# A change to a kernel

A Trainium2 kernel in Tile. Each change is traced through the code before it is run; then its result is given, and at the end why.

## The inputs

From the reference program:

~~~python
D_MODEL = 1024
BATCH = 1
SEQ = 2048
DEPTH = 2
N_MIXERS = 2
N_ATTN_LAYERS = (DEPTH + 1) // 2
N_POOL_LAYERS = DEPTH // 2
N_HEADS = 16
QK_NOPE_DIM = 64
QK_ROPE_DIM = 32
V_HEAD_DIM = 64
Q_LORA_RANK = 256
KV_LORA_RANK = 128
ROPE_THETA = 10000.0
Q_BLOCK = 128
POOL_WINDOWS = (2, 4, 8, 16)
N_POOL_GROUPS = 4
POOL_GROUP_DIM = D_MODEL // N_POOL_GROUPS
N_EXPERT_GROUPS = 8
EXPERTS_PER_GROUP = 8
N_EXPERTS = N_EXPERT_GROUPS * EXPERTS_PER_GROUP
TOP_K_IN_GROUP = 2
D_EXPERT = 256
EXPERT_BLOCK = 128
DEEPNORM_ALPHA = (2 * DEPTH) ** 0.25
DEEPNORM_BETA = (8 * DEPTH) ** -0.25
LN_EPS = 1e-5
RMS_EPS = 1e-6
kernel_name = 'mla_pool_hier_moe_deepnorm'
_drawn_inputs = setup_inputs
def setup_inputs(seed: int = 0) -> dict:
    key = jax.random.key(seed)
    ks = jax.random.split(key, 24)
    f32 = jnp.float32
    nrm = lambda k, shape, s: jax.random.normal(k, shape, f32) * s
    LAT = Q_LORA_RANK + KV_LORA_RANK + QK_ROPE_DIM
    return {
        'x': jax.random.normal(ks[0], (BATCH, SEQ, D_MODEL), f32),
        'positions': (jnp.arange(SEQ, dtype=jnp.int32)[None, :]
                      + jax.random.randint(ks[1], (BATCH, 1), 0, 4096, dtype=jnp.int32)),
        'ln_g': 1.0 + nrm(ks[2], (DEPTH, 2, D_MODEL), 0.02),
        'ln_b': nrm(ks[3], (DEPTH, 2, D_MODEL), 0.02),
        'mla_w_in': nrm(ks[4], (N_ATTN_LAYERS, D_MODEL, LAT), D_MODEL ** -0.5),
        'mla_q_norm': 1.0 + nrm(ks[5], (N_ATTN_LAYERS, Q_LORA_RANK), 0.02),
        'mla_w_uq': nrm(ks[6], (N_ATTN_LAYERS, Q_LORA_RANK, N_HEADS * (QK_NOPE_DIM + QK_ROPE_DIM)), Q_LORA_RANK ** -0.5),
        'mla_kv_norm': 1.0 + nrm(ks[7], (N_ATTN_LAYERS, KV_LORA_RANK), 0.02),
        'mla_w_ukv': nrm(ks[8], (N_ATTN_LAYERS, KV_LORA_RANK, N_HEADS * (QK_NOPE_DIM + V_HEAD_DIM)), KV_LORA_RANK ** -0.5),
        'mla_w_o': nrm(ks[9], (N_ATTN_LAYERS, N_HEADS * V_HEAD_DIM, D_MODEL), (N_HEADS * V_HEAD_DIM) ** -0.5 * DEEPNORM_BETA),
        'pool_w': nrm(ks[10], (N_POOL_LAYERS, N_POOL_GROUPS, POOL_GROUP_DIM, POOL_GROUP_DIM), POOL_GROUP_DIM ** -0.5 * DEEPNORM_BETA),
        'pool_b': nrm(ks[11], (N_POOL_LAYERS, D_MODEL), 0.02),
        'pool_scale': 1.0 + nrm(ks[12], (N_POOL_LAYERS, D_MODEL), 0.1),
        'moe_w_grp': nrm(ks[13], (DEPTH, D_MODEL, N_EXPERT_GROUPS), D_MODEL ** -0.5),
        'moe_b_grp': nrm(ks[14], (DEPTH, N_EXPERT_GROUPS), 0.01),
        'moe_w_exp': nrm(ks[15], (DEPTH, D_MODEL, N_EXPERTS), D_MODEL ** -0.5),
        'moe_b_exp': nrm(ks[16], (DEPTH, N_EXPERTS), 0.01),
        'moe_w1': nrm(ks[17], (DEPTH, N_EXPERTS, D_MODEL, D_EXPERT), D_MODEL ** -0.5),
        'moe_w3': nrm(ks[18], (DEPTH, N_EXPERTS, D_MODEL, D_EXPERT), D_MODEL ** -0.5),
        'moe_w2': nrm(ks[19], (DEPTH, N_EXPERTS, D_EXPERT, D_MODEL), D_EXPERT ** -0.5 * DEEPNORM_BETA),
    }
def setup_inputs(seed=0):
    import zlib
    import numpy as np
    out = dict(_drawn_inputs(seed))
    spreads = {}
    factors = {'mla_q_norm': 8.0,
     'mla_kv_norm': 8.0,
     'pool_b': 3.723,
     'moe_b_grp': 7.327,
     'moe_b_exp': 26.989}
    for name, (base, spread) in spreads.items():
        noise = np.random.default_rng([zlib.crc32(name.encode()), seed]).standard_normal(out[name].shape)
        drawn = base * np.exp(spread * noise) if base else spread * noise
        out[name] = __import__('jax').numpy.asarray(drawn.astype(out[name].dtype))
    for name, factor in factors.items():
        out[name] = (out[name] * factor).astype(out[name].dtype)
    return out
~~~

## The kernel

This version passes the check below. Parts that the changes do not touch are left out, as marked.

~~~python
import math
from contextlib import ExitStack
import numpy as np
import concourse.bass as bass
import concourse.tile as tile
from concourse import mybir
F32 = mybir.dt.float32
F32R = mybir.dt.float32r
BF16 = mybir.dt.bfloat16
I32 = mybir.dt.int32
U32 = mybir.dt.uint32
AF = mybir.ActivationFunctionType
ALU = mybir.AluOpType
AX = mybir.AxisListType
PSUM = bass.MemoryType.PSUM
DRAM = bass.MemoryType.DRAM
P = 128
S = 2048
D = 1024
NT = S // P
ND = D // P
NE = 64
NP = NE // 2
HP = P // 2
NFLEX = 3
# ... lines 26 to 31 stand in the diff
NF = F // P
EMPTY = 1.0e6
H = 16
DN = 64
DR = 32
DV = 64
QL = 256
KL = 128
LAT = QL + KL + DR
DQ = DN + DR
TB = 512
NB = S // TB
SCALE = DQ ** -0.5
# ... lines 45 to 49 left out
class Consts:
    pass
def make_consts(tc, pool):
    nc = tc.nc
    c = Consts()
    c.ident = pool.tile([P, P], F32, name="ident")
    nc.gpsimd.memset(c.ident, 1.0)
    nc.gpsimd.affine_select(c.ident, c.ident, pattern=[[-1, P]], compare_op=ALU.is_equal, fill=0.0,
                            base=0, channel_multiplier=1)
    c.ones = pool.tile([P, P], F32, name="ones")
    nc.gpsimd.memset(c.ones, 1.0)
# ... lines 61 to 63 left out
    nc.gpsimd.affine_select(c.trib, c.onesb, pattern=[[1, P]], compare_op=ALU.is_gt, fill=0.0,
                            base=0, channel_multiplier=-1)
    c.triinc = pool.tile([P, P], F32, name="triinc")
    nc.gpsimd.affine_select(c.triinc, c.ones, pattern=[[1, P]], compare_op=ALU.is_ge, fill=0.0,
                            base=0, channel_multiplier=-1)
    c.fold = pool.tile([P, P], F32, name="fold")
    nc.gpsimd.affine_select(c.fold[:, 0:HP], c.ones[:, 0:HP], pattern=[[-1, HP]], compare_op=ALU.is_equal, fill=0.0,
                            base=0, channel_multiplier=1)
    nc.gpsimd.affine_select(c.fold[:, HP:], c.ones[:, HP:], pattern=[[1, HP]], compare_op=ALU.is_equal, fill=0.0,
                            base=HP + 1 - P - HP, channel_multiplier=1)
    c.iotai = pool.tile([P, P], I32, name="iotai")
    nc.gpsimd.iota(c.iotai, pattern=[[1, P]], base=0, channel_multiplier=0)
# ... lines 76 to 78 left out
    nc.gpsimd.iota(c.toki, pattern=[[P, NT]], base=1, channel_multiplier=1)
# ... lines 80 to 95 left out
    for _ in range(n):
        yield
def split(nc, hi, lo, src, lo_engine=None):
    nc.scalar.copy(hi, src)
    (lo_engine or nc.vector).tensor_tensor(lo, src, hi.bitcast(F32), op=ALU.subtract)
# ... lines 101 to 111 left out
def rope_tables(tc, pool, w, positions, invf, rsign):
    nc = tc.nc
    g, v = nc.gpsimd, nc.vector
    cos_all = pool.tile([P, S], F32, name="cos")
    sin_all = pool.tile([P, S], F32, name="sin")
    fr = pool.tile([P, 2], F32, name="fr")
    nc.scalar.dma_start(fr[:, 0:1], invf)
    nc.scalar.dma_start(fr[:, 1:2], rsign)
    def block(b):
        sl = slice(b * TB, (b + 1) * TB)
        cos, sin = cos_all[:, sl], sin_all[:, sl]
        pi = w.tile([P, TB], I32, name="posi", bufs=1)
        nc.scalar.dma_start(pi, positions[sl].partition_broadcast(P))
        ang = w.tile([P, TB], F32, name="ang", bufs=1)
        g.tensor_scalar(ang, pi, fr[:, 0:1], 0.0, op0=ALU.mult, op1=ALU.add)
        k = w.tile([P, TB], F32, name="turns", bufs=1)
        magic = 12582912.0
        g.tensor_scalar(k, ang, 1.0 / TWO_PI, magic, op0=ALU.mult, op1=ALU.add)
        g.tensor_scalar(k, k, -magic, 1.0, op0=ALU.add, op1=ALU.mult)
        yield
        c1 = 6.28125
        c2 = float(np.float32(round((TWO_PI - c1) * 2 ** 21) / 2 ** 21))
        c3 = TWO_PI - c1 - c2
        for cc in (c1, c2, c3):
            v.scalar_tensor_tensor(ang, k, -cc, ang, op0=ALU.mult, op1=ALU.add)
        yield
        v.tensor_scalar(k, ang, PI_LO, -PI_LO, op0=ALU.min, op1=ALU.max)
        v.tensor_scalar(cos, ang, math.pi / 2, None, op0=ALU.add)
        v.tensor_scalar(ang, cos, math.pi, -TWO_PI, op0=ALU.is_gt, op1=ALU.mult)
        g.tensor_tensor(ang, cos, ang, op=ALU.add)
        yield
        v.tensor_scalar(ang, ang, PI_LO, -PI_LO, op0=ALU.min, op1=ALU.max)
        yield
        nc.scalar.activation(sin, k, AF.Sin)
        nc.scalar.activation(cos, ang, AF.Sin)
        yield
# ... lines 148 to 161 stand in the diff
            nc.sync.dma_start(xr[t], I["xT"][:, t * P:t * P + 256].rearrange("(k p) t -> p k t", p=P))
        def wtiles(pool, shape, nm):
            return [pool.tile(shape, F32R, name=nm + s, bufs=1) for s in "HL"]
        def wsplit(wt, ap, lo_engine=None, width=1024):
            for i in range(wt[0].shape[1]):
                for j in range(0, wt[0].shape[2], width):
                    n = min(width, wt[0].shape[2] - j)
                    raw = pa.tile([P, 1024], F32, name="wraw", bufs=3)
                    nc.sync.dma_start(raw[:, :n], ap[i * P:(i + 1) * P, j:j + n])
                    yield
                    split(nc, wt[0][:, i, j:j + n], wt[1][:, i, j:j + n], raw[:, :n], lo_engine)
        win = wtiles(pa, [P, ND, LAT], "win")
        wuq = wtiles(p1, [P, QL // P, H * DQ], "wuq")
        wkv = wtiles(p1, [P, 1, H * (DN + DV)], "wkv")
# ... lines 176 to 182 stand in the diff
            if t % 2 == 0 and t not in xr:
                load_x(t)
            yield from wait_stages(4)
            xH = pa.tile([P, ND, P], F32R, name="xH")
            xL = pa.tile([P, ND, P], F32R, name="xL")
            src = xr[t - t % 2][:, :, (t % 2) * P:(t % 2 + 1) * P]
            for h in range(2):
                hs = slice(4 * h, 4 * h + 4)
                split(nc, xH[:, hs], xL[:, hs], src[:, hs])
                yield
            pl = psa.tile([P, LAT], F32, name="pl")
            for k in range(ND):
                for n, (a, w) in enumerate(((xH, win[0]), (xL, win[0]), (xH, win[1]))):
                    nc.tensor.matmul(pl, a[:, k, :], w[:, k, :], start=(k == 0 and n == 0), stop=(k == ND - 1 and n == 2))
                if k % 2:
                    yield
            sq = pa.tile([P, QL], F32, name="sq", bufs=1)
            ss = pa.tile([P, 2], F32, name="ss")
            nc.scalar.activation(sq, pl[:, 0:QL], AF.Square, accum_out=ss[:, 0:1])
            nc.scalar.activation(sq[:, 0:KL], pl[:, QL:QL + KL], AF.Square, accum_out=ss[:, 1:2])
            yield
            rs = pa.tile([P, 2], F32, name="rs")
            for i, n in enumerate((QL, KL)):
                nc.vector.tensor_scalar(rs[:, i:i + 1], ss[:, i:i + 1], 1.0 / n, RMS_EPS, op0=ALU.mult, op1=ALU.add)
                rsqrt(nc, pa, rs[:, i:i + 1])
            yield
            ln = pa.tile([P, LAT], F32, name="ln")
            nc.vector.tensor_scalar(ln[:, QL:QL + KL], pl[:, QL:QL + KL], rs[:, 1:2], None, op0=ALU.mult)
            nc.vector.tensor_copy(ln[:, QL + KL:], pl[:, QL + KL:])
            nc.scalar.activation(ln[:, 0:QL], pl[:, 0:QL], AF.Copy, scale=rs[:, 0:1])
            yield
            if tt == 0:
                cc[b] = (p2.tile([P, 3, TB], F32R, name="cH"), p2.tile([P, 3, TB], F32R, name="cL"),
                         p2.tile([DR, TB], F32, name="kr", bufs=1))
            cH, cL, kr = cc[b]
            pc = psa.tile([P, 4, P], F32, name="pc")
            for i in range(3):
                nc.tensor.transpose(pc[:, i, :], ln[:, i * P:(i + 1) * P], c.ident)
            nc.tensor.transpose(pc[:DR, 3, :], ln[:, QL + KL:], c.ident)
            yield
            sl = slice(tt * P, (tt + 1) * P)
            for i in range(3):
                nc.scalar.activation(cH[:, i, sl], pc[:, i, :], AF.Copy, scale=gq[:, i:i + 1])
# ... lines 226 to 230 left out
        def proj(b, col, w, ks, c0):
            cH, cL, kr = cc[b]
            pt = ps.tile([P, TB], F32, name="pt", bufs=4)
# ... lines 234 to 260 left out
        def key(b, tb, i):
            pt = proj(b, i, wkv, 1, 2)
            yield
            yield from halves(pt, K[:, 2 * i:2 * i + 2, :, tb].rearrange("s h d t -> (h d) s t"))
        def query(b, tb, i):
            pt = proj(b, i, wuq, 2, 0)
            yield
            yield from halves(pt, QN[:, 2 * i:2 * i + 2, :, tb].rearrange("s h d t -> (h d) s t"))
        def query_rope(b, tb, i):
            pt = proj(b, H // 2 + i, wuq, 2, 0)
            yield
            y = p2.tile([P, TB], F32, name="qy")
            yield from rope(y, pt, P, tb)
            yield from halves(y, QR[:, 4 * i:4 * i + 4, :, tb].rearrange("s h d t -> (h d) s t"))
        def value(b, tb, tt):
            cH, cL, kr = cc[b]
            v = p2.tile([P, H * DV], F32, name="v")
            sl = slice(tt * P, (tt + 1) * P)
            pvs = []
            for j in range(2):
                pv = ps.tile([P, TB], F32, name="pt", bufs=4)
                pvs.append(pv)
                cs = slice(H * DN + j * TB, H * DN + (j + 1) * TB)
                for n, (a, w) in enumerate(((cH, wkv[0]), (cL, wkv[0]), (cH, wkv[1]))):
                    nc.tensor.matmul(pv, a[:, 2, sl], w[:, 0, cs], start=(n == 0), stop=(n == 2))
            yield
            nc.scalar.copy(v[:, 0:TB], pvs[0])
            nc.vector.tensor_copy(v[:, TB:], pvs[1])
            t0 = b * TB + tt * P
            nc.sync.dma_start(V[t0:t0 + P, :], v)
        def jobs(b):
            tb = slice(b * TB, (b + 1) * TB)
            a = (b, tb)
# ... lines 294 to 300 left out
        def at(slot, g):
            starts.setdefault(slot, []).append(g)
        load_x(0)
        at(0, wsplit(win, I["w_in"]))
        for t in range(4):
            at(4 + 4 * t, latents(t))
        at(10, wsplit(wkv, I["w_ukv"]))
        at(14, wsplit(wuq, I["w_uq"]))
        base = 4 + 4 * 3 + 17
        per = 27
        for b in range(NB):
            at(max(0, base + b * per - 10), rope_block(b))
            for i, j in enumerate(jobs(b)):
                at(base + b * per + i, j)
# ... lines 315 to 320 stand in the diff
        nc = tc.nc
        self.tc, self.nc, self.c = tc, nc, c
        self.work, self.psum = work, psum
        self.wr = pool.tile([P, ND, NG + NE], F32, name="wr")
        nc.sync.dma_start(self.wr[:, :, 0:NG], w_grp.rearrange("(k p) g -> p k g", p=P))
        nc.sync.dma_start(self.wr[:, :, NG:], w_exp.rearrange("(k p) g -> p k g", p=P))
        self.br = pool.tile([P, NG + NE], F32, name="br")
        nc.scalar.dma_start(self.br[:, 0:NG], b_grp.partition_broadcast(P))
        nc.scalar.dma_start(self.br[:, NG:], b_exp.partition_broadcast(P))
        self.ohsum = pool.tile([P, NE], BF16, name=f"ohsum{tag}")
        nc.gpsimd.memset(self.ohsum, 0.0)
        self.exp_ = pool.tile([P, NT, 2], F32, name=f"rexp{tag}")
        self.pos = pool.tile([P, NT, 2], F32, name=f"rpos{tag}")
        self.val = pool.tile([P, NT, 2, 2], F32, name=f"rval{tag}")
        for k in range(2):
            nc.gpsimd.tensor_scalar(self.val[:, :, k, 0], c.tok1, 1.0, float(k * S), op0=ALU.mult, op1=ALU.add)
        self.ptab = psum1.tile([P, 2, NE], F32, name="ptab")
    def tile(self, t, xT):
        nc, c, w = self.nc, self.c, self.work
        pl = self.psum.tile([P, NG + NE], F32, name="plog")
        for k in range(ND):
            nc.tensor.matmul(pl, xT(k), self.wr[:, k, :], start=(k == 0), stop=(k == ND - 1))
        yield
        lg = w.tile([P, NG + NE], F32, name="lg", bufs=4)
        nc.vector.tensor_tensor(lg, pl, self.br, op=ALU.add)
# ... lines 346 to 357 left out
        nc.scalar.activation(ge, lg[:, 0:NG], AF.Exp, bias=ngm, accum_out=gs)
        yield
        tmp = w.tile([P, NJ, NG], F32, name="esel", bufs=4)
        nc.vector.tensor_tensor(tmp, lg[:, NG:].rearrange("p (g j) -> p j g", g=NG),
                                goh.unsqueeze(1).broadcast_to([P, NJ, NG]), op=ALU.mult)
        es = w.tile([P, NJ], F32, name="es", bufs=4)
        nc.vector.tensor_reduce(es, tmp, axis=AX.X, op=ALU.add)
# ... lines 365 to 378 left out
        ps = w.tile([P, 1], F32, name="ps", bufs=4)
        nc.scalar.activation(pe, em[:, 0:2], AF.Exp, bias=nem, accum_out=ps)
        den = w.tile([P, 1], F32, name="den", bufs=4)
        nc.vector.tensor_tensor(den, ps, gs, op=ALU.mult)
# ... lines 383 to 397 left out
        nc.vector.tensor_tensor(rk, oh, pr.unsqueeze(1).broadcast_to([P, 2, NE]), op=ALU.mult)
        nc.vector.tensor_reduce(self.pos[:, t, :], rk, axis=AX.X, op=ALU.add)
        yield
        for k in range(2):
# ... lines 402 to 404 left out
            nc.vector.tensor_tensor(ov, oh[:, k, :].unsqueeze(1).broadcast_to([P, 2, NE]),
                                    self.val[:, t, k, :].unsqueeze(2).broadcast_to([P, 2, NE]), op=ALU.mult)
            nc.tensor.matmul(self.ptab, ohp, ov, start=(t == 0 and k == 0), stop=(t == NT - 1 and k == 1))
    def finish(self, pool, tag):
        nc, c, w = self.nc, self.c, self.work
        tab = w.tile([P, 2, NE], F32, name="ftab", bufs=1)
        nc.vector.tensor_copy(tab, self.ptab)
        pf = self.psum.tile([P, 2, NP], F32, name="plog")
        nc.tensor.matmul(pf, c.fold, tab[:, :, NP:], start=True, stop=True)
        fb = w.tile([P, 2, NP], F32, name="ffb", bufs=1)
        nc.vector.tensor_copy(fb, pf)
        sh, own = slice(HP, P), slice(0, HP)
        for v in range(2):
            nc.vector.scalar_tensor_tensor(fb[sh, v, :], tab[sh, 0, 0:NP], 0.5, fb[sh, v, :], op0=ALU.is_lt, op1=ALU.mult)
        self.gate = pool.tile([P, NE], F32, name=f"gate{tag}")
        nc.vector.tensor_copy(self.gate[:, 0:NP], tab[:, 1, 0:NP])
        nc.vector.tensor_copy(self.gate[own, NP:], fb[sh, 1, :])
        nc.vector.tensor_copy(self.gate[sh, NP:], fb[own, 1, :])
        val = w.tile([P, 2, NP], F32, name="fval", bufs=1)
        nc.gpsimd.memset(val, 0.0)
        nc.vector.tensor_copy(val[own, 0, :], tab[own, 0, 0:NP])
        nc.vector.tensor_tensor(val[sh, 0, :], tab[sh, 0, 0:NP], fb[sh, 0, :], op=ALU.add)
        nc.vector.tensor_copy(val[own, 1, :], fb[own, 0, :])
        self.isrc, self.idst = slot_rows(nc, w, pool, val.rearrange("p a b -> p (a b)"), NE, tag)
def slot_rows(nc, w, pool, val, n, tag):
# ... lines 430 to 432 left out
    nc.vector.tensor_scalar(em, v, 0.5, EMPTY, op0=ALU.is_lt, op1=ALU.mult)
    d = w.tile([P, n], F32, name="srd", bufs=1)
    nc.vector.scalar_tensor_tensor(d, v, -1.0, em, op0=ALU.add, op1=ALU.add)
    hi = w.tile([P, n], F32, name="srh", bufs=1)
    nc.vector.tensor_scalar(hi, d, S - 0.5, float(-S), op0=ALU.is_gt, op1=ALU.mult)
    s = w.tile([P, n], F32, name="srs", bufs=1)
    nc.vector.tensor_tensor(s, d, hi, op=ALU.add)
    idst = pool.tile([P, n], I32, name=f"idst{tag}")
    nc.vector.tensor_copy(idst, d)
# ... lines 442 to 605 stand in the diff
        nc.vector.tensor_scalar(nm, total[:, 0:1], total[:, 1:2], -1.0 / D, op0=ALU.add, op1=ALU.mult)
    else:
        nc.vector.tensor_scalar(nm, total, -1.0 / D, None, op0=ALU.mult)
    yield
    sq = w.tile([P, D], BF16, name="lnsq", bufs=1)
    rs = w.tile([P, 1], F32, name="lnrs", bufs=4)
    nc.scalar.activation(sq, z, AF.Square, bias=nm, accum_out=rs)
    yield
    nc.vector.tensor_scalar(rs, rs, 1.0 / D, LN_EPS, op0=ALU.mult, op1=ALU.add)
    rsqrt(nc, w, rs)
    nb = w.tile([P, 1], F32, name="lnnb", bufs=4)
    nc.vector.tensor_tensor(nb, nm, rs, op=ALU.mult)
    yield
    nc.scalar.activation(z, z, AF.Identity, bias=nb, scale=rs)
class Norm:
    def __init__(self, tc, pool, work, g, b, tag):
        nc = tc.nc
        self.nc, self.work = nc, work
        self.g = pool.tile([P, D], F32, name=f"lng{tag}")
        self.b = pool.tile([P, D], F32, name=f"lnb{tag}")
        nc.scalar.dma_start(self.g, g.partition_broadcast(P))
        nc.scalar.dma_start(self.b, b.partition_broadcast(P))
    def __call__(self, dst, z, total):
        nc = self.nc
        yield from normalize(nc, self.work, z, total)
# ... lines 631 to 634 left out
def transposed(nc, c, ps, work, x, out):
    xT = work.tile([P, ND, P], F32, name="rxT")
    out.append(xT)
    for half in range(2):
        pt = ps.tile([P, 4, P], F32, name="rpt", bufs=2)
        for j in range(4):
            k = half * 4 + j
            nc.tensor.transpose(pt[:, j, :], x[:, k * P:(k + 1) * P], c.ident)
        yield
        nc.scalar.copy(xT[:, half * 4:half * 4 + 4, :], pt)
class OutWeights:
    def __init__(self, tc, I, pool):
        self.nc, self.w_o = tc.nc, I["w_o"]
        self.parts = [self.pair(pool, k) for k in range(NWO)]
# ... lines 649 to 651 left out
    def fill(self, k, raw):
        self.nc.sync.dma_start(raw, self.w_o[k * P:(k + 1) * P, :])
        split(self.nc, *self.parts[k], raw)
def output_projection(tc, c, I, wo, OT, X1, rt_pool, prefetch):
    nc = tc.nc
    with ExitStack() as ctx:
        p1 = ctx.enter_context(tc.tile_pool(name="op1", bufs=1, reuse_waits="tile"))
        ps = ctx.enter_context(tc.tile_pool(name="op_ps", bufs=2, space=PSUM, reuse_waits="tile"))
        ps1 = ctx.enter_context(tc.tile_pool(name="op_ps1", bufs=1, space=PSUM, reuse_waits="tile"))
        w = ctx.enter_context(tc.tile_pool(name="op2", bufs=2, reuse_waits="tile"))
        for k in range(NWO, ND):
            wo.parts.append(wo.pair(p1, k))
            wo.fill(k, w.tile([P, D], F32, name="z", bufs=4))
        rt = Router(tc, c, rt_pool, w, ps, ps1, I["w_grp"][0], I["b_grp"][0], I["w_exp"][0], I["b_exp"][0], "0")
        norm = Norm(tc, p1, w, I["ln_g"][0, 0], I["ln_b"][0, 0], "00")
        def token_tile(t):
# ... lines 668 to 692 left out
            yield from rt.tile(t, lambda k: xT[0][:, k, :])
# ... lines 694 to 712 left out
class PoolMixer:
    def __init__(self, tc, c, I, pool):
        self.tc, self.c, self.I = tc, c, I
        self.band = [pool.tile([P, 4, P], F32, name=f"band{i}") for i in range(3)]
        self.pw = pool.tile([P, 4, 2, F], F32, name="pw")
        self.ag = pool.tile([P, D], F32, name="ag")
        self.gcol = pool.tile([P, ND], F32, name="gcol")
        self.cpair = pool.tile([P, D], F32R, name="cpair")
        self.csel = pool.tile([P, P], F32R, name="csel")
    def build(self, row, square):
        nc, c, I = self.tc.nc, self.c, self.I
# ... lines 724 to 728 left out
        for g, win in enumerate((2, 4, 8, 16)):
            yield
            first, same, before = (b[:, g, :] for b in self.band)
            nc.gpsimd.affine_select(same, c.ones, pattern=[[1, P]], compare_op=ALU.is_ge, fill=0.0,
                                    base=0, channel_multiplier=-1)
            nc.gpsimd.affine_select(same, same, pattern=[[-1, P]], compare_op=ALU.is_gt, fill=0.0,
                                    base=win, channel_multiplier=1)
# ... lines 736 to 742 left out
            nc.gpsimd.affine_select(before, before, pattern=[[-1, P]], compare_op=ALU.is_gt, fill=0.0,
                                    base=win - P, channel_multiplier=1)
# ... lines 745 to 764 left out
def pool_layer(tc, c, I, mixer, X1, Y, X3, rt_pool, prefetch):
    nc = tc.nc
    with ExitStack() as ctx:
        p1 = ctx.enter_context(tc.tile_pool(name="pl1", bufs=1, reuse_waits="tile"))
        ps = ctx.enter_context(tc.tile_pool(name="pl_ps", bufs=2, space=PSUM, reuse_waits="tile"))
        ps1 = ctx.enter_context(tc.tile_pool(name="pl_ps1", bufs=1, space=PSUM, reuse_waits="tile"))
        w = ctx.enter_context(tc.tile_pool(name="pl2", bufs=2, reuse_waits="tile"))
# ... lines 772 to 774 left out
        def token_tile(t):
# ... lines 776 to 785 left out
            for half in range(2):
                pt = ps1.tile([P, 4, P], F32, name="rpt", bufs=2)
                for j in range(4):
                    k = half * 4 + j
                    ks = slice(k * P, (k + 1) * P)
# ... lines 791 to 828 left out
class Moe:
    def __init__(self, tc, c, X, Y, w1, w3, w2, wpool, tag):
        self.tc, self.nc, self.c = tc, tc.nc, c
        self.X, self.Y = X, Y
        self.w1, self.w3, self.w2 = w1, w3, w2
        self.wpool, self.tag = wpool, tag
        self.ahead = 3
        self.w, self.scat = {}, []
# ... lines 837 to 868 left out
            pt = self.psum.tile([P, 4, P], F32, name="pt", bufs=2)
# ... lines 870 to 876 left out
        pt = self.psum.tile([P, ND, HP], F32, name="ptb", bufs=1)
# ... lines 878 to 896 left out
    def turn_h(self, h, which=0):
        nc = self.nc
        pt = self.psum.tile([P, NF, P], F32, name="pt2", bufs=1)
# ... lines 900 to 913 left out
            py = self.psum.tile([P, 512], F32, name="py", bufs=2)
# ... lines 915 to 926 left out
    def main(self, rt, pool, psum, aside=None):
# ... lines 928 to 939 left out
        for i in range(NE + 1):
            p, side = i // 2, i % 2
# ... lines 942 to 970 left out
    def counts(self):
# ... lines 972 to 991 left out
        nc.vector.tensor_reduce(ov, cmp, axis=AX.X, op=ALU.add)
# ... lines 993 to 997 left out
        member, after = col("member", NE), col("after", NE)
        nc.vector.tensor_scalar(member, c.iota[:NE, 0:NE], cum[:, 0:1], None, op0=ALU.is_ge)
        nc.vector.tensor_scalar(after, c.iota[:NE, 0:NE], cum[:, 1:2], None, op0=ALU.is_ge)
        nc.vector.tensor_tensor(member, member, after, op=ALU.subtract)
# ... lines 1002 to 1028 left out
    def table(self, expert, first, tag):
# ... lines 1030 to 1032 left out
        vs = pool.tile([P, NT * 2, 2], F32, name="vs", bufs=1)
# ... lines 1034 to 1037 left out
        pt = self.psum.tile([P, NF, P], F32, name="pt2", bufs=1)
# ... lines 1039 to 1048 left out
    def overflow(self):
# ... lines 1050 to 1052 left out
        with tc.If(n > 0):
# ... lines 1054 to 1058 left out
            for j in range(NFLEX + 1):
                if j < NFLEX:
                    h = self.up(xT.pop(j), 0, w[j][0], self.flex[j][0])
# ... lines 1062 to 1064 left out
                if j > 0:
                    self.scatter(self.down(hT.pop(j - 1), w[j - 1][1]), self.flex[j - 1][2])
# ... lines 1067 to 1069 left out
        with tc.For_i(0, n):
# ... lines 1071 to 1074 left out
            nc.vector.tensor_tensor(jm, self.bl, joh.unsqueeze(1).broadcast_to([P, 2, NE]), op=ALU.mult)
            eb = pool.tile([P, 2], F32, name="eb", bufs=1)
            nc.vector.tensor_reduce(eb, jm, axis=AX.X, op=ALU.add)
# ... lines 1078 to 1085 left out
def program(tc, I, out):
    nc = tc.nc
    with ExitStack() as ctx:
        dp = ctx.enter_context(tc.tile_pool(name="dram", bufs=1, space=DRAM))
        cp = ctx.enter_context(tc.tile_pool(name="consts", bufs=1, reuse_waits="tile"))
        X1 = dp.tile([S, D], F32, name="X1")
        X3 = dp.tile([S, D], F32, name="X3")
        Y = [dp.tile([2 * S, D], F32, name=f"Y{i}") for i in range(2)]
        QN = dp.tile([2, H, DN, S], F32, name="QN")
        QR = dp.tile([2, H, DR, S], F32, name="QR")
        K = dp.tile([2, H, DN, S], F32, name="K")
        KR = dp.tile([2, DR, S], F32, name="KR")
        V = dp.tile([S, H * DV], F32, name="V")
# ... lines 1099 to 1109 stand in the diff
            with tc.tile_pool(name="mp", bufs=2, reuse_waits="tile") as mp, tc.tile_pool(name="mps", bufs=2, space=PSUM, reuse_waits="tile") as mps:
                aside = mixer and mixer.build(lambda: mp.tile([P, D], F32, name="y", bufs=2),
                                              lambda: mp.tile([P, P], F32, name="ohv", bufs=2))
                moe[i].main(rt, mp, mps, aside)
                moe[i].overflow()
        rt = output_projection(tc, c, I, wo, OT, X1, rp, moe[0].prefetch())
        wos.close()
        with tc.tile_pool(name="mix", bufs=1, reuse_waits="tile") as mix:
            mixer = PoolMixer(tc, c, I, mix)
            experts(0, rt, mixer)
            rt = pool_layer(tc, c, I, mixer, X1, Y[0], X3, rp, moe[1].prefetch())
        experts(1, rt)
        with tc.tile_pool(name="fin1", bufs=1, reuse_waits="tile") as p1, tc.tile_pool(name="fin2", bufs=3, reuse_waits="tile") as w:
            norm = Norm(tc, p1, w, I["ln_g"][1, 1], I["ln_b"][1, 1], "11")
            def token_tile(t):
                sl = slice(t * P, (t + 1) * P)
                z = []
                yield from residual(nc, w, X3, Y[1], sl, z)
                o = w.tile([P, D], F32, name="fo")
                yield from norm(o, *z)
                nc.sync.dma_start(out[sl, :], o)
            run_slots({t: [token_tile(t)] for t in range(NT)})
def kernel(**inputs):
    import concourse.bacc as bacc
    from concourse.bass_utils import run_bass_kernel_spmd
    a = {k: np.asarray(v) for k, v in inputs.items()}
    w_in = a["mla_w_in"][0]
    w_uq = a["mla_w_uq"][0].reshape(QL, H, DQ)
    w_ukv = a["mla_w_ukv"][0].reshape(KL, H, DN + DV)
    rot = w_uq[:, :, DN:]
    freq = np.power(np.float32(10000.0), -np.arange(0, DR, 2, dtype=np.float32) / np.float32(DR))
    arrays = {
        "xT": a["x"][0].T,
        "x": a["x"][0],
        "positions": a["positions"][0],
        "invf": np.tile(freq, P // (DR // 2))[:, None],
        "rsign": np.tile(np.repeat(np.float32([-1, 1]), DR // 2), P // DR)[:, None],
        "w_in": w_in,
        "w_uq": np.concatenate([w_uq[:, :, :DN].reshape(QL, -1), rot.reshape(QL, -1)], axis=1),
        "w_ukv": np.concatenate([w_ukv[:, :, :DN].reshape(KL, -1), w_ukv[:, :, DN:].reshape(KL, -1)], axis=1),
# ... lines 1150 to 1167 left out
    I = {k[3:-5]: nc.dram_tensor(k, v.shape, mybir.dt.from_np(v.dtype), kind="ExternalInput").ap()
# ... lines 1169 to 1174 left out
~~~

## The check

Each version is built for the chip and then run in the instruction-level simulator with its race detector on. The run must end, and the outputs must be finite and agree with the reference within bounds. A version can fail by a data race, a semaphore race, a deadlock, NaN or inf, wrong values, a read of memory that it has not written, or a refusal by the build. The simulator fills memory that was never written with NaN and refuses most reads of bytes that still belong to an earlier tile. Tile gives a tile its slot at its first write; tiles of one tag take their slots in the order in which the code first writes them, while other ready work may be reordered; a deadlock over slots is found when the kernel is built.

## Change 1, to the kernel above

~~~diff
--- before.py
+++ after.py
@@ -26,6 +26,7 @@
 FLEX_AT = (12, 24, 36)
 FAR = 8192
 NWO = 5
+LATE = 60
 NG = 8
 NJ = 8
 F = 256
@@ -148,14 +149,14 @@
         g.tensor_scalar(sin, sin, fr[:, 1:2], 0.0, op0=ALU.mult, op1=ALU.add)
     return cos_all, sin_all, block
 SWAP = [(i + DR // 2) % DR for i in range(DR)]
-def projections(tc, c, I, QN, QR, K, KR, V):
+def projections(tc, c, I, QN, QR, K, KR, V, after):
     nc = tc.nc
-    with ExitStack() as ctx:
-        pa = ctx.enter_context(tc.tile_pool(name="pj0", bufs=2, reuse_waits="tile"))
-        p1 = ctx.enter_context(tc.tile_pool(name="pj1", bufs=1, reuse_waits="tile"))
-        p2 = ctx.enter_context(tc.tile_pool(name="pj2", bufs=2, reuse_waits="tile"))
-        psa = ctx.enter_context(tc.tile_pool(name="pj_ps0", bufs=2, space=PSUM, reuse_waits="tile"))
-        ps = ctx.enter_context(tc.tile_pool(name="pj_ps", bufs=2, space=PSUM, reuse_waits="tile"))
+    with ExitStack() as ctx, ExitStack() as ctxa:
+        pa = ctxa.enter_context(tc.tile_pool(name="pj0", bufs=2, reuse_waits="tile"))
+        psa = ctxa.enter_context(tc.tile_pool(name="pj_ps0", bufs=2, space=PSUM, reuse_waits="tile"))
+        p1 = ctx.enter_context(tc.tile_pool(name="pj1", bufs=1, side="right", reuse_waits="tile"))
+        p2 = ctx.enter_context(tc.tile_pool(name="pj2", bufs=2, side="right", reuse_waits="tile"))
+        ps = ctx.enter_context(tc.tile_pool(name="pj_ps", bufs=2, side="right", space=PSUM, reuse_waits="tile"))
         xr = {}
         def load_x(t):
             xr[t] = pa.tile([P, ND, 256], F32, name="xr")
@@ -176,7 +177,7 @@
         gq = p1.tile([P, 3], F32, name="gq")
         nc.scalar.dma_start(gq[:, 0:2], I["q_norm"].rearrange("(k p) -> p k", p=P))
         nc.scalar.dma_start(gq[:, 2:3], I["kv_norm"].rearrange("(k p) -> p k", p=P))
-        cos, sin, rope_block = rope_tables(tc, p1, p2, I["positions"], I["invf"], I["rsign"])
+        cos, sin, rope_block = rope_tables(tc, p1, pa, I["positions"], I["invf"], I["rsign"])
         cc = {}
         def latents(t):
             b, tt = divmod(t, TB // P)
@@ -315,6 +316,12 @@
             if b + 1 < NB:
                 for i in range(4):
                     at(base + b * per - 11 + 7 * i, latents(4 * b + 4 + i))
+        def behind():
+            ctxa.close()
+            for i, _ in enumerate(after()):
+                if i % 2:
+                    yield
+        at(base + 3 * per + LATE, behind())
         run_slots(starts)
 class Router:
     def __init__(self, tc, c, pool, work, psum, psum1, w_grp, b_grp, w_exp, b_exp, tag):
@@ -442,164 +449,184 @@
     isrc = pool.tile([P, n], I32, name=f"isrc{tag}")
     nc.vector.tensor_copy(isrc, s)
     return isrc, idst
-def attention(tc, c, QN, QR, K, KR, V, M, OT, wo):
-    nc = tc.nc
-    with ExitStack() as ctx:
-        p0 = ctx.enter_context(tc.tile_pool(name="at0", bufs=1, reuse_waits="tile"))
-        pq = ctx.enter_context(tc.tile_pool(name="atq", bufs=2, reuse_waits="tile"))
-        p1 = ctx.enter_context(tc.tile_pool(name="at1", bufs=1, reuse_waits="tile"))
-        p2 = ctx.enter_context(tc.tile_pool(name="at2", bufs=2, reuse_waits="tile"))
-        psm = ctx.enter_context(tc.tile_pool(name="at_psm", bufs=2, space=PSUM, reuse_waits="tile"))
-        pso = ctx.enter_context(tc.tile_pool(name="at_pso", bufs=2, space=PSUM, reuse_waits="tile"))
-        ps = ctx.enter_context(tc.tile_pool(name="at_ps", bufs=2, space=PSUM, reuse_waits="tile"))
-        identb = p0.tile([P, P], BF16, name="identb")
-        nc.vector.tensor_copy(identb, c.ident)
-        maskb = p0.tile([P, P], BF16, name="maskb")
-        nc.gpsimd.memset(maskb, 0.0)
-        nc.gpsimd.affine_select(maskb, maskb, pattern=[[-1, P]], compare_op=ALU.is_ge, fill=-1.0e30,
+class Attention:
+    def __init__(self, tc, c, QN, QR, K, KR, V, M, OT):
+        self.tc, self.nc, self.c = tc, tc.nc, c
+        self.QN, self.QR, self.K, self.KR, self.V, self.M, self.OT = QN, QR, K, KR, V, M, OT
+        self.kt, self.vs, self.qs, self.ready, self.live = {}, {}, {}, set(), {}
+        self.order = [(hp, b) for hp in range(H // 2) for b in range(NB)]
+        self.ctx = ExitStack()
+        self.maxima_of_all = self.all_maxima()
+    def pool(self, name, bufs, **kw):
+        return self.ctx.enter_context(self.tc.tile_pool(name=name, bufs=bufs, reuse_waits="tile", **kw))
+    def begin(self):
+        nc, c = self.nc, self.c
+        self.p0 = p0 = self.pool("at0", 1)
+        self.pq = self.pool("atq", 2)
+        self.psm = self.pool("at_psm", 2, space=PSUM)
+        self.identb = p0.tile([P, P], BF16, name="identb")
+        nc.vector.tensor_copy(self.identb, c.ident)
+        self.maskb = p0.tile([P, P], BF16, name="maskb")
+        nc.gpsimd.memset(self.maskb, 0.0)
+        nc.gpsimd.affine_select(self.maskb, self.maskb, pattern=[[-1, P]], compare_op=ALU.is_ge, fill=-1.0e30,
                                 base=0, channel_multiplier=1)
-        maskt = p0.tile([P, P], BF16, name="maskt")
-        nc.gpsimd.memset(maskt, 0.0)
-        nc.gpsimd.affine_select(maskt, maskt, pattern=[[1, P]], compare_op=ALU.is_ge, fill=-1.0e30,
+        self.maskt = p0.tile([P, P], BF16, name="maskt")
+        nc.gpsimd.memset(self.maskt, 0.0)
+        nc.gpsimd.affine_select(self.maskt, self.maskt, pattern=[[1, P]], compare_op=ALU.is_ge, fill=-1.0e30,
                                 base=0, channel_multiplier=-1)
-        kt = [(p0, p1)[i // 2].tile([DQ + 1, 2, S], F32R, name=f"k{i}") for i in range(4)]
-        for i in range(4):
-            nc.vector.memset(kt[i][DQ:DQ + 1, 0].bitcast(F32), 1.0)
-        vs, qs, ready = {}, {}, set()
-        def load_pair(hp, b):
-            tb = slice(b * TB, (b + 1) * TB)
-            if b == 0:
-                vs[hp] = pq.tile([P, NT, P], F32, name="vt")
-            for h in (2 * hp, 2 * hp + 1):
-                nc.sync.dma_start(kt[h % 4][0:DN, :, tb].bitcast(F32), K[:, h, :, tb].rearrange("s d t -> d s t"))
-                if h < 4:
-                    nc.sync.dma_start(kt[h][DN:DQ, :, tb].bitcast(F32), KR[:, :, tb].rearrange("s d t -> d s t"))
-            nc.sync.dma_start(vs[hp][:, 4 * b:4 * b + 4, :],
-                              V[tb, hp * P:(hp + 1) * P].rearrange("(t p) d -> p t d", p=P))
-        def load_queries(hp, b):
-            tb = slice(b * TB, (b + 1) * TB)
-            q = pq.tile([DQ + 1, 2, 2, TB], F32R, name="q", bufs=4)
-            qs[hp, b] = q
+        self.new_keys(p0, 0, 1)
+        self.load_queries(0, 0)
+        for b in range(NB - 1):
+            self.load_pair(0, b)
+            yield
+            for _ in range(8 * (b + 1) + 1):
+                next(self.maxima_of_all)
+                yield
+    def new_keys(self, pool, *heads):
+        for h in heads:
+            self.kt[h] = pool.tile([DQ + 1, 2, S], F32R, name=f"k{h}")
+            self.nc.vector.memset(self.kt[h][DQ:DQ + 1, 0].bitcast(F32), 1.0)
+    def load_pair(self, hp, b):
+        nc = self.nc
+        tb = slice(b * TB, (b + 1) * TB)
+        if b == 0:
+            self.vs[hp] = self.pq.tile([P, NT, P], F32, name="vt")
+        for h in (2 * hp, 2 * hp + 1):
+            kt = self.kt[h % 4]
+            nc.sync.dma_start(kt[0:DN, :, tb].bitcast(F32), self.K[:, h, :, tb].rearrange("s d t -> d s t"))
+            if h < 4:
+                nc.sync.dma_start(kt[DN:DQ, :, tb].bitcast(F32), self.KR[:, :, tb].rearrange("s d t -> d s t"))
+        nc.sync.dma_start(self.vs[hp][:, 4 * b:4 * b + 4, :],
+                          self.V[tb, hp * P:(hp + 1) * P].rearrange("(t p) d -> p t d", p=P))
+    def load_queries(self, hp, b):
+        nc = self.nc
+        tb = slice(b * TB, (b + 1) * TB)
+        self.qs[hp, b] = q = self.pq.tile([DQ + 1, 2, 2, TB], F32R, name="q", bufs=4)
+        for j in range(2):
+            nc.sync.dma_start(q[0:DN, j].bitcast(F32), self.QN[:, 2 * hp + j, :, tb].rearrange("s d t -> d s t"))
+            nc.sync.dma_start(q[DN:DQ, j].bitcast(F32), self.QR[:, 2 * hp + j, :, tb].rearrange("s d t -> d s t"))
+    def maxima(self, hp, b):
+        nc = self.nc
+        q = self.qs[hp, b]
+        mx = self.pq.tile([P, 2, 4, 4], F32, name="mx")
+        if b < 3:
+            nc.gpsimd.memset(mx, -3.0e38)
+        for tt in range(4):
             for j in range(2):
-                nc.sync.dma_start(q[0:DN, j].bitcast(F32), QN[:, 2 * hp + j, :, tb].rearrange("s d t -> d s t"))
-                nc.sync.dma_start(q[DN:DQ, j].bitcast(F32), QR[:, 2 * hp + j, :, tb].rearrange("s d t -> d s t"))
-        def maxima(hp, b):
-            q = qs[hp, b]
-            mx = pq.tile([P, 2, 4, 4], F32, name="mx")
-            if b < 3:
-                nc.gpsimd.memset(mx, -3.0e38)
-            for tt in range(4):
-                for j in range(2):
-                    kh = kt[(2 * hp + j) % 4]
-                    for ch in range(b + 1):
-                        n = TB if ch < b else (tt + 1) * P
-                        pm = psm.tile([P, TB], F32, name="pm", bufs=2)
-                        diag = ch == b
-                        nm = max(n, 2 * P)
-                        nc.tensor.matmul(pm[:, :nm], q[0:DQ, j, 0, tt * P:(tt + 1) * P],
-                                         kh[0:DQ, 0, ch * TB:ch * TB + nm], start=True, stop=not diag)
-                        if diag:
-                            nc.tensor.matmul(pm[:, n - P:n], identb, maskb, start=False, stop=True)
-                        nc.vector.tensor_reduce(mx[:, j, tt, ch:ch + 1], pm[:, :n], axis=AX.X, op=ALU.max)
-                        yield
-            mc = pq.tile([P, 2, 4], F32, name="mc")
-            nc.vector.tensor_reduce(mc, mx, axis=AX.X, op=ALU.max)
-            yield
-            pt = psm.tile([P, TB], F32, name="pm", bufs=2)
-            nc.tensor.transpose(pt[:8, :P], mc.rearrange("p j t -> p (j t)"), c.ident)
-            mr = pq.tile([8, P], F32R, name="mr")
-            nc.vector.tensor_scalar(mr, pt[:8, :P], -1.0, None, op0=ALU.mult)
-            nc.sync.dma_start(M[hp, b], mr.bitcast(F32))
-            ready.add((hp, b))
+                kh = self.kt[(2 * hp + j) % 4]
+                for ch in range(b + 1):
+                    n = TB if ch < b else (tt + 1) * P
+                    pm = self.psm.tile([P, TB], F32, name="pm", bufs=2)
+                    diag = ch == b
+                    nm = max(n, 2 * P)
+                    nc.tensor.matmul(pm[:, :nm], q[0:DQ, j, 0, tt * P:(tt + 1) * P],
+                                     kh[0:DQ, 0, ch * TB:ch * TB + nm], start=True, stop=not diag)
+                    if diag:
+                        nc.tensor.matmul(pm[:, n - P:n], self.identb, self.maskb, start=False, stop=True)
+                    nc.vector.tensor_reduce(mx[:, j, tt, ch:ch + 1], pm[:, :n], axis=AX.X, op=ALU.max)
+                    yield
+        mc = self.pq.tile([P, 2, 4], F32, name="mc")
+        nc.vector.tensor_reduce(mc, mx, axis=AX.X, op=ALU.max)
+        yield
+        pt = self.psm.tile([P, TB], F32, name="pm", bufs=2)
+        nc.tensor.transpose(pt[:8, :P], mc.rearrange("p j t -> p (j t)"), self.c.ident)
+        mr = self.pq.tile([8, P], F32R, name="mr")
+        nc.vector.tensor_scalar(mr, pt[:8, :P], -1.0, None, op0=ALU.mult)
+        nc.sync.dma_start(self.M[hp, b], mr.bitcast(F32))
+        self.ready.add((hp, b))
+        for j in range(2):
+            nc.sync.dma_start(q[DQ:DQ + 1, j, 0, :].bitcast(F32),
+                              self.M[hp, b, 4 * j:4 * j + 4].rearrange("t p -> (t p)").unsqueeze(0))
+    def all_maxima(self):
+        for i, x in enumerate(self.order):
+            if 0 < i + 1 < len(self.order) and self.order[i + 1] != (0, NB - 1):
+                self.load_queries(*self.order[i + 1])
+            yield from self.maxima(*x)
+    def finish(self, hp, b, po, acc):
+        nc = self.nc
+        yield
+        pl = self.ps.tile([P, TB], F32, name="sc", bufs=4)
+        for j in range(2):
+            nc.tensor.matmul(pl[j * DV:(j + 1) * DV, :], self.c.ones[:, 0:DV], acc[:, j], start=True, stop=True)
+        yield
+        rl = self.p2.tile([P, TB], F32, name="rl", bufs=1)
+        nc.vector.reciprocal(rl, pl)
+        yield
+        o = self.p2.tile([P, TB], F32, name="o", bufs=1)
+        nc.vector.tensor_tensor(o, po, rl, op=ALU.mult)
+        yield
+        t = self.p2.tile([P, 2, TB], F32R, name="ot")
+        split(nc, t[:, 0], t[:, 1], o, nc.gpsimd)
+        yield
+        queue = nc.scalar if (hp, b) == self.order[-1] else nc.sync
+        queue.dma_start(self.OT[:, hp * P:(hp + 1) * P, b * TB:(b + 1) * TB].rearrange("s d t -> d s t"), t.bitcast(F32))
+    def scores(self, hp, b, k):
+        nc = self.nc
+        q = self.qs[hp, b]
+        d = k - 4 * b
+        c0 = max(d, 0) * P
+        cm = min(c0, TB - 2 * P)
+        ks = slice(k * P, (k + 1) * P)
+        pe = self.p2.tile([P, 2, TB], F32, name="pe", bufs=4)
+        for j in range(2):
+            kk = self.kt[(2 * hp + j) % 4]
+            sc = self.ps.tile([P, TB], F32, name="sc", bufs=4)
+            nc.tensor.matmul(sc[:, cm:], kk[0:DQ, 0, ks], q[0:DQ, j, 1, cm:], start=True, stop=False)
+            nc.tensor.matmul(sc[:, cm:], kk[0:DQ, 1, ks], q[0:DQ, j, 0, cm:], start=False, stop=False)
+            nc.tensor.matmul(sc[:, cm:], kk[0:DQ + 1, 0, ks], q[0:DQ + 1, j, 0, cm:], start=False, stop=d < 0)
+            if d >= 0:
+                nc.tensor.matmul(sc[:, c0:c0 + P], self.identb, self.maskt, start=False, stop=True)
+            nc.scalar.activation(pe[:, j, c0:], sc[:, c0:], AF.Exp, scale=SCALE)
+        return pe, c0
+    def apply(self, hp, b, k, pe, c0):
+        nc = self.nc
+        if k == 0:
+            self.live[hp, b] = (self.pso.tile([P, TB], F32, name="po", bufs=2),
+                                self.p2.tile([P, 2, TB], F32, name="acc"))
+        po, acc = self.live[hp, b]
+        last = k == 4 * b + 3
+        for j in range(2):
+            nc.tensor.matmul(po[j * DV:(j + 1) * DV, c0:], self.vs[hp][:, k, j * DV:(j + 1) * DV], pe[:, j, c0:],
+                             start=(k == 0), stop=last)
+        if k == 0:
+            nc.gpsimd.tensor_scalar(acc, pe, 1.0, 0.0, op0=ALU.mult, op1=ALU.add)
+        else:
             for j in range(2):
-                nc.sync.dma_start(q[DQ:DQ + 1, j, 0, :].bitcast(F32),
-                                  M[hp, b, 4 * j:4 * j + 4].rearrange("t p -> (t p)").unsqueeze(0))
-        def finish(hp, b, po, acc):
-            yield
-            pl = ps.tile([P, TB], F32, name="sc", bufs=4)
-            for j in range(2):
-                nc.tensor.matmul(pl[j * DV:(j + 1) * DV, :], c.ones[:, 0:DV], acc[:, j], start=True, stop=True)
-            yield
-            rl = p2.tile([P, TB], F32, name="rl", bufs=1)
-            nc.vector.reciprocal(rl, pl)
-            yield
-            o = p2.tile([P, TB], F32, name="o", bufs=1)
-            nc.vector.tensor_tensor(o, po, rl, op=ALU.mult)
-            yield
-            t = p2.tile([P, 2, TB], F32R, name="ot")
-            split(nc, t[:, 0], t[:, 1], o, nc.gpsimd)
-            yield
-            last = (hp, b) == (H // 2 - 1, NB - 1)
-            (nc.scalar if last else nc.sync).dma_start(OT[:, hp * P:(hp + 1) * P, b * TB:(b + 1) * TB].rearrange("s d t -> d s t"), t.bitcast(F32))
-        steps = [(hp, b, k) for hp in range(H // 2) for b in range(NB) for k in range(4 * b + 4)]
-        live = {}
-        def scores(hp, b, k):
-            q = qs[hp, b]
-            d = k - 4 * b
-            c0 = max(d, 0) * P
-            cm = min(c0, TB - 2 * P)
-            ks = slice(k * P, (k + 1) * P)
-            pe = p2.tile([P, 2, TB], F32, name="pe", bufs=4)
-            for j in range(2):
-                kk = kt[(2 * hp + j) % 4]
-                sc = ps.tile([P, TB], F32, name="sc", bufs=4)
-                nc.tensor.matmul(sc[:, cm:], kk[0:DQ, 0, ks], q[0:DQ, j, 1, cm:], start=True, stop=False)
-                nc.tensor.matmul(sc[:, cm:], kk[0:DQ, 1, ks], q[0:DQ, j, 0, cm:], start=False, stop=False)
-                nc.tensor.matmul(sc[:, cm:], kk[0:DQ + 1, 0, ks], q[0:DQ + 1, j, 0, cm:], start=False, stop=d < 0)
-                if d >= 0:
-                    nc.tensor.matmul(sc[:, c0:c0 + P], identb, maskt, start=False, stop=True)
-                nc.scalar.activation(pe[:, j, c0:], sc[:, c0:], AF.Exp, scale=SCALE)
-            return pe, c0
-        def apply(hp, b, k, pe, c0):
-            if k == 0:
-                live[hp, b] = pso.tile([P, TB], F32, name="po", bufs=2), p2.tile([P, 2, TB], F32, name="acc")
-            po, acc = live[hp, b]
-            last = k == 4 * b + 3
-            for j in range(2):
-                nc.tensor.matmul(po[j * DV:(j + 1) * DV, c0:], vs[hp][:, k, j * DV:(j + 1) * DV], pe[:, j, c0:],
-                                 start=(k == 0), stop=last)
-            if k == 0:
-                nc.gpsimd.tensor_scalar(acc, pe, 1.0, 0.0, op0=ALU.mult, op1=ALU.add)
-            else:
-                for j in range(2):
-                    e = nc.vector if (2 * k + j) % 3 == 0 else nc.gpsimd
-                    e.tensor_tensor(acc[:, j, c0:], acc[:, j, c0:], pe[:, j, c0:], op=ALU.add)
-            return finish(hp, b, *live.pop((hp, b))) if last else None
-        order = [(hp, b) for hp in range(H // 2) for b in range(NB)]
-        def all_maxima():
-            for i, x in enumerate(order):
-                if i + 1 < len(order):
-                    load_queries(*order[i + 1])
-                yield from maxima(*x)
-        mg = all_maxima()
-        load_queries(0, 0)
-        for b in range(NB):
-            load_pair(0, b)
-        for _ in range(40):
-            next(mg)
+                e = nc.vector if (2 * k + j) % 3 == 0 else nc.gpsimd
+                e.tensor_tensor(acc[:, j, c0:], acc[:, j, c0:], pe[:, j, c0:], op=ALU.add)
+        return self.finish(hp, b, *self.live.pop((hp, b))) if last else None
+    def run(self, wo):
+        self.load_queries(0, NB - 1)
+        self.load_pair(0, NB - 1)
+        p1 = self.pool("at1", 1)
+        self.p2 = self.pool("at2", 2)
+        self.pso = self.pool("at_pso", 2, space=PSUM)
+        self.ps = self.pool("at_ps", 2, space=PSUM)
+        self.new_keys(p1, 2, 3)
+        steps = [(hp, b, k) for hp, b in self.order for k in range(4 * b + 4)]
         pending, active = [], []
         for i, (hp, b, k) in enumerate(steps):
             if i % 40 == 0 and 2 <= i // 40 < 2 + NWO:
-                raw = p2.tile([P, 2, TB], F32R, name="ot").bitcast(F32)
+                raw = self.p2.tile([P, 2, TB], F32R, name="ot").bitcast(F32)
                 wo.fill(i // 40 - 2, raw.rearrange("p a b -> p (a b)"))
             if k == 0 and hp + 1 < H // 2:
-                load_pair(hp + 1, b)
-            while (hp, b) not in ready:
-                next(mg)
-            pe, c0 = scores(hp, b, k)
+                self.load_pair(hp + 1, b)
+            while (hp, b) not in self.ready:
+                next(self.maxima_of_all)
+            pe, c0 = self.scores(hp, b, k)
             for _ in range(9 * (i + 1) // 4 - 9 * i // 4):
-                next(mg, None)
+                next(self.maxima_of_all, None)
             for g in list(active):
                 if next(g, g) is g:
                     active.remove(g)
             pending.append((hp, b, k, pe, c0))
             if len(pending) > 1:
-                g = apply(*pending.pop(0))
+                g = self.apply(*pending.pop(0))
                 if g:
                     active.append(g)
-        g = apply(*pending.pop(0))
-        for _ in g:
+        for _ in self.apply(*pending.pop(0)):
             pass
+        self.ctx.close()
 def normalize(nc, w, z, total):
     nm = w.tile([P, 1], F32, name="lnnm", bufs=4)
     if total.shape[1] == 2:
@@ -1099,11 +1126,12 @@
         M = dp.tile([H // 2, NB, 8, P], F32, name="M")
         OT = dp.tile([2, H * DV, S], F32, name="OT")
         c = make_consts(tc, cp)
-        projections(tc, c, I, QN, QR, K, KR, V)
         rp = ctx.enter_context(tc.tile_pool(name="rt", bufs=1, reuse_waits="tile"))
+        attn = Attention(tc, c, QN, QR, K, KR, V, M, OT)
+        projections(tc, c, I, QN, QR, K, KR, V, attn.begin)
         wos = ctx.enter_context(ExitStack())
         wo = OutWeights(tc, I, wos.enter_context(tc.tile_pool(name="wo", bufs=1, side="right", reuse_waits="tile")))
-        attention(tc, c, QN, QR, K, KR, V, M, OT, wo)
+        attn.run(wo)
         wp = ctx.enter_context(tc.tile_pool(name="wp", bufs=3, reuse_waits="tile"))
         moe = [Moe(tc, c, X, Y[i], I["w1"][i], I["w3"][i], I["w2"][i], wp, str(i)) for i, X in enumerate((X1, X3))]
         def experts(i, rt, mixer=None):
~~~

### Trace

1. The diff, hunk by hunk.
 - `LATE = 60` is a slot offset.
 - `projections` gains `after`. `pj0` and `pj_ps0` go into `ctxa` on the left side; `pj1`, `pj2` and `pj_ps` move to `side="right"`.
 - `rope_tables` takes its work tiles `posi`, `ang`, `turns` from `pa` instead of `p2`.
 - `behind()` closes `ctxa`, then drives `after()` from slot `base + 3 * per + LATE`.
 - `attention` becomes `Attention`: `begin` opens `at0`, `atq`, `at_psm`, loads head pair 0 for b = 0..2 and steps the maxima generator; `run` loads b = 3, opens `at1`, `at2`, `at_pso`, `at_ps` and makes k2, k3.
 - `program` opens `rt` before the projections.

2. Are `pj0` tiles used after `ctxa.close()`? base = 4+12+17 = 33, so `behind` starts at slot 33+81+60 = 174. The last `rope_block(3)` starts at 33+81-10 = 104 and has five yields. The last `latents` starts at 33+54-11+21 = 97, with about twenty stages. Both are far below 174. Lines 234 to 260 are left out, but `key`, `query` and `value` show only `p2` and `ps` tiles. This closes.

3. PSUM banks. `pj_ps0` has pl and pc, two buffers each: 4 banks. `pj_ps` has pt with 4. After the close, `at_psm` takes 2 beside pt's 4. In `run`, 2 (pm) + 2 (po) + 4 (sc) = 8, with `pj_ps` closed when `projections` returned. It fits.

4. SBUF. `at0` + `atq` while `pj1`, `pj2` live: k0, k1 = 32768, three masks 768, vt 16384, q 4 × 8192 = 32768, and small tiles of about 1.4 KB, so near 84 KB where `pj0` held about 82 KB. `rt` adds a few KB. The `pj2` tiles of the omitted lines prevent a total. In `run` the live set equals the old attention's.

5. Who writes DRAM before `begin` reads it? `load_pair(0, b)` for b ≤ 2 and the queries of (0,0), (0,1), (0,2) are traced from slot 174. The jobs of b = 2 start by about 33+54+26 = 113. `load_queries(0, 3)` and `load_pair(0, 3)` come in `run`, after all the projections. The generator skips `(0, NB - 1)`, so that query is loaded once. Dependencies on the DRAM tiles are tracked.

6. How far does the maxima generator advance in `begin`? `for _ in range(8 * (b + 1) + 1)` gives 9, 17 and 25. `maxima(0, b)` yields 8(b+1) times plus once after mc: 9, 17, 25. After b = 0 it rests behind mc of (0,0); the next call finishes (0,0), loads q(0,2) and starts (0,1) with both key blocks present. After b = 2 it rests behind mc of (0,2). Total: 51 calls. Nothing unloaded is read here. The removed code made 40 calls.

7. Does the larger lead matter in `run`? Each step makes `9 * (i + 1) // 4 - 9 * i // 4` calls, 90 per head pair of 40 steps, while a head pair's maxima take 8(1+2+3+4)+4 = 84 yields. The lead therefore grows by 6 calls per pair. On the other side, `load_pair(hp + 1, b)` is traced at step 40·hp + {0, 4, 12, 24}, and it overwrites `kt[h % 4]` in place. Maxima of (hp, b) start at call 84·hp + {1, 10, 27, 52}.

8. First trip: (1,0) starts at call 85. 51 + floor(9(i+1)/4) ≥ 85 gives i = 15; its keys were loaded at i = 0. Late trip: (6,0) starts at call 505, at i = 201; load at 200. (6,3) starts at call 556: 505 steps' worth, i+1 = 225, i = 224; load at the top of step 224. These still hold, the last with no step to spare.

9. Last trip: (7,0) starts at call 589. After step 239, 51 + floor(9·240/4) = 51 + 540 = 591 calls have been made; after step 238, 51 + 537 = 588. So calls 589, 590 and 591 fall in step 239. `load_pair(7, 0)` is traced at step 240. The three calls compute `kh = self.kt[(2 * hp + j) % 4]` for heads 14 and 15, that is kt[2], kt[3], which still hold heads 10 and 11 of pair 5.

10. With the old start of 40: call 589 needs 549 calls, i+1 = 244, i = 243, behind the load at 240. (7,3) at call 640 needs 600, i = 266, behind 264. The old lead was safe; with 51, (7,1) starts at i = 243 against a load at 244, (7,2) at 250 against 252, (7,3) at 261 against 264.

11. Does the `while (hp, b) not in self.ready` loop change the count? It could only add calls, and with this lead it never runs short. Does a dependency correct the order? Tile orders the early matmul against the later DMA as a write after read, so the stale read is preserved. No race, and the bytes are initialised in the same k2, k3 tiles, so no refusal of a read.

12. Could query slots deadlock? q(7,0) waits for the scores of (6,0), steps 240 to 243, which use kt[0], kt[1] and need neither the maxima of (7,0) nor `load_pair(7, 0)`. No cycle appears on the printed lines.

13. Effect of the stale keys. Row DQ of q holds minus a maximum taken over another head's keys. In exact arithmetic the shift cancels between po and acc; only the exponent's range matters. Norm gains have factor 8, so q elements and the 64 nope elements of k are near 8, a score has spread near 8·8·8 = 512, and SCALE = 96^-0.5 makes about 52. In early rows of tile 0 the difference of two independent maxima has spread near 74. The masks still hold, so row 0 has one key. A shift beyond +88 makes `AF.Exp` overflow fp32; one beyond about -104 makes every term 0.

14. Over 128 rows in each of several stale tiles, some rows pass those limits. Then po and pl are inf or 0, `reciprocal(rl, pl)` gives 0 or inf, and `po * rl` is inf·0 = NaN. It goes through OT into the projection.

15. Weighing: pools, banks and DRAM order hold; the SBUF total stays unproven. The certain fault is the 51-call head start, which carries pair 7's maxima past the loads of its keys. Finite wrong values are less likely than NaN, since the shift cancels except where the range breaks. The forecast is NaN in the attention output of the last head pair.

Verdict before the run: it produces NaN or inf (chance of passing: 5 in 100).

### Result

The version produced NaN or inf.

~~~text
NonfiniteError: dt.float32@sc_10254_set:[[512, 128], [1, 512]]_acted has 1 nonfinite elements, 0.00152587890625%
~~~

## Trying a fix

Step 9 found it: calls 589 to 591 read pair 5's keys before `load_pair(7, 0)`. The message fits: one element of a 128 by 512 `sc` tile, 0.0015 percent of 65536, leaves `AF.Exp` nonfinite. Skipping steps 0 to 4, eleven calls, restores the former schedule.

~~~diff
--- before.py
+++ after.py
@@ -615,5 +615,5 @@
                 next(self.maxima_of_all)
             pe, c0 = self.scores(hp, b, k)
-            for _ in range(9 * (i + 1) // 4 - 9 * i // 4):
+            for _ in range(9 * (i + 1) // 4 - 9 * i // 4 if i >= 5 else 0):
                 next(self.maxima_of_all, None)
             for g in list(active):
~~~

From step 5 the total is 51 - 11 + floor(9(i+1)/4), the old 40-call schedule: call 589 falls at step 243, behind the load at 240, and call 640 at 266, behind 264. Blocks (0, 0) and (0, 1) are ready before step 5, so the `while` loop adds nothing. Pools and allocation order stay as in a version that already built. The remaining risk is a fault later than the last head pair. Chance of passing: 92 in 100.

The patched version passed the check.

By count, with the eleven calls skipped the last maxima follow their loads, and the passing run bears that cause out; it was not run on a chip. The patch cures the fault for this schedule and keeps `begin`'s early maxima. It gives up their extra lead: steps 0 to 4 make no paced calls. The surplus of 6 calls per pair stays, with nothing in the code to guard it. The per-step rate in `run` is another place to mend, by matching 84 calls per pair.

## Why change 1 failed

`kt[h % 4]` is overwritten in place, so trace order decides which keys the maxima read: a call that reads key block `ch` of a head pair has to come after that pair's `load_pair` of that block. That rule comes from the code, and Tile keeps whichever order is traced. What protected these lines before the change was only the smaller start of 40, which outlasted the surplus through pair 7. A chip would be harmed too: the emitted program reads the wrong head's keys (not run).

The trace in hindsight. The forecast was right, by the true cause. Step 9 decided it, and the counts in steps 6 to 10 recompute, as does the old lead of 40. Step 8 slips in a unit only: its "505 steps' worth" is 505 calls, made by step 224.

Step 15 is false in "NaN in the attention output of the last head pair": the message stops earlier, at an activation of `sc`. Step 14's path through `reciprocal` is therefore not what was reported, and its "some rows pass those limits" was an estimate that the result bears out for overflow only.

Steps 2, 4 and 5 leaned on left-out lines. The failing version got as far as the exponentials, which settles the space doubt of step 4 and the build-time slot deadlock of step 12. The patched version then passed with the pools unchanged and the projections' DRAM writes traced before the same reads.

To carry over. When a change gives a paced generator a larger head start over in-place buffer loads, compare its calls per period with its yields, and test the last period: a surplus of 6 calls per head pair fails only at the end.
